# A change to a kernel

A Trainium2 kernel in raw Bass. Each change is traced through the code before it is run; then its result is given, and at the end why.

## The inputs

From the reference program:

~~~python
D_MODEL = 2048
BATCH = 1
SEQ = 256
DEPTH = 1
DEC_BATCH = 8
DEC_SEQ = 1
PAST_LEN = 2048
PAGE_SIZE = 128
N_MEM = 256
CHUNK = 128
GMLP_GROUPS = 6
GMLP_GROUP_DIM = 128
GMLP_WIDTH = GMLP_GROUPS * GMLP_GROUP_DIM
POOL_WINDOWS = (2, 4, 8, 16)
POOL_GROUPS = len(POOL_WINDOWS)
POOL_GROUP_DIM = 192
POOL_WIDTH = POOL_GROUPS * POOL_GROUP_DIM
POOL_STATE = max(POOL_WINDOWS) - 1
XA_HEADS = 4
XA_HEAD_DIM = 128
XA_WIDTH = XA_HEADS * XA_HEAD_DIM
N_BRANCHES = 3
IN_WIDTH = 2 * GMLP_WIDTH + POOL_WIDTH + XA_WIDTH + N_BRANCHES * D_MODEL
SPLITS = (GMLP_WIDTH, 2 * GMLP_WIDTH, 2 * GMLP_WIDTH + POOL_WIDTH,
          2 * GMLP_WIDTH + POOL_WIDTH + XA_WIDTH)
N_EXPERT_GROUPS = 4
EXPERTS_PER_GROUP = 8
N_EXPERTS = N_EXPERT_GROUPS * EXPERTS_PER_GROUP
TOP_K = 2
D_EXPERT = 512
EPS = 1e-6
kernel_name = "hybrid_gmlp_pool_memxattn_hmoe_step"
_drawn_inputs = setup_inputs
def setup_inputs(seed: int = 0) -> dict:
    key = jax.random.key(seed)
    ks = iter(jax.random.split(key, 48))
    f32 = jnp.float32
    def nrm(shape, scale):
        return jax.random.normal(next(ks), shape, f32) * scale
    def gain(shape):
        return 1.0 + 0.05 * jax.random.normal(next(ks), shape, f32)
    G, E = N_EXPERT_GROUPS, EXPERTS_PER_GROUP
    return {
        "x_prompt": nrm((BATCH, SEQ, D_MODEL), 1.0),
        "x_sample": nrm((DEC_BATCH, DEC_SEQ, D_MODEL), 1.0),
        "mem_prompt": nrm((BATCH, N_MEM, D_MODEL), 1.0),
        "cache_mem_k": nrm((DEPTH, DEC_BATCH, N_MEM, XA_HEADS, XA_HEAD_DIM), 1.0),
        "cache_mem_v": nrm((DEPTH, DEC_BATCH, N_MEM, XA_HEADS, XA_HEAD_DIM), 1.0),
        "state_pool": nrm((DEPTH, DEC_BATCH, POOL_STATE, POOL_WIDTH), 1.0),
        "g_mix": gain((DEPTH, D_MODEL)),
        "w_in": nrm((DEPTH, D_MODEL, IN_WIDTH), D_MODEL ** -0.5),
        "ln_v_g": gain((DEPTH, GMLP_WIDTH)),
        "ln_v_b": nrm((DEPTH, GMLP_WIDTH), 0.02),
        "w_s": nrm((DEPTH, GMLP_GROUPS, CHUNK, CHUNK), CHUNK ** -0.5),
        "b_s": gain((DEPTH, GMLP_GROUPS, CHUNK)),
        "w_pool": nrm((DEPTH, POOL_GROUPS, POOL_GROUP_DIM, POOL_GROUP_DIM), POOL_GROUP_DIM ** -0.5),
        "pool_scale": gain((DEPTH, POOL_WIDTH)),
        "g_mem": gain((DEPTH, D_MODEL)),
        "w_mkv": nrm((DEPTH, D_MODEL, 2 * XA_WIDTH), D_MODEL ** -0.5),
        "w_br_a": nrm((DEPTH, GMLP_WIDTH, D_MODEL), GMLP_WIDTH ** -0.5),
        "w_br_b": nrm((DEPTH, POOL_WIDTH, D_MODEL), POOL_WIDTH ** -0.5),
        "w_br_c": nrm((DEPTH, XA_WIDTH, D_MODEL), XA_WIDTH ** -0.5),
        "w_o": nrm((DEPTH, D_MODEL, D_MODEL), D_MODEL ** -0.5),
        "g_ffn": gain((DEPTH, D_MODEL)),
        "w_rg": nrm((DEPTH, D_MODEL, G), D_MODEL ** -0.5),
        "b_rg": nrm((DEPTH, G), 0.01),
        "w_re": nrm((DEPTH, G, D_MODEL, E), D_MODEL ** -0.5),
        "b_re": nrm((DEPTH, G, E), 0.01),
        "w_gate": nrm((DEPTH, G, E, D_MODEL, D_EXPERT), D_MODEL ** -0.5),
        "w_up": nrm((DEPTH, G, E, D_MODEL, D_EXPERT), D_MODEL ** -0.5),
        "w_down": nrm((DEPTH, G, E, D_EXPERT, D_MODEL), D_EXPERT ** -0.5),
        "g_final": gain((D_MODEL,)),
    }
def setup_inputs(seed=0):
    import zlib
    import numpy as np
    out = dict(_drawn_inputs(seed))
    spreads = {}
    factors = {'ln_v_b': 2.935, 'b_re': 8.39}
    for name, (base, spread) in spreads.items():
        noise = np.random.default_rng([zlib.crc32(name.encode()), seed]).standard_normal(out[name].shape)
        drawn = base * np.exp(spread * noise) if base else spread * noise
        out[name] = __import__('jax').numpy.asarray(drawn.astype(out[name].dtype))
    for name, factor in factors.items():
        out[name] = (out[name] * factor).astype(out[name].dtype)
    return out
~~~

## The kernel

This version passes the check below. Parts that the changes do not touch are left out, as marked.

~~~python
import concourse.bass as bass
from concourse import mybir
# ... lines 3 to 8 stand in the diff
AX = mybir.AxisListType
P = 128
D = 2048
KT = D // P
TP, TS = 256, 8
T = TP + TS
TILES = ((0, P), (P, P), (TP, TS))
NM = 256
NH, DH = 4, 128
GG = 6
# ... lines 19 to 23 left out
NG, NE = 4, 8
NX = NG * NE
DE = 512
EPS = 1e-6
SCALE = float(DH) ** -0.5
CAP = 32
EPR = 4
# ... lines 31 to 37 stand in the diff
PIECES = 2
Z_COLS = (768, 1024, 1280, 2304, 2560, 1536, 1792, 2048, 0, 256, 512)
GATE_COL = 2816
Z_V, Z_Q, Z_P, Z_U, Z_G = 8, 14, 18, 24, 30
# ... lines 42 to 44 left out
CPR = 24
CREDIT = 8
# ... lines 47 to 55 left out
JOINT, QUARTER = 4, 4
K_JOINT = KT - JOINT
_n = 0
def _span(count):
    global _n
    _n += count
    return _n - count
A_R = _span(1)
A_VR = _span(2)
A_RM = _span(1)
A_VN = _span(6)
A_SC, A_HO = [0] * NH, [0] * NH
A_SC[0] = _span(1)
A_SC[1] = _span(1)
A_SS = _span(1)
A_HO[0] = _span(1)
A_ST = _span(1)
A_SC[2] = _span(1)
A_HO[1] = _span(1)
A_SC[3] = _span(1)
A_SO = _span(1)
A_HO[2] = _span(1)
A_OT = _span(1)
A_HO[3] = _span(1)
A_MX = _span(5)
A_PL = _span(6)
A_O = _span(KT)
A_LT = _span(1)
A_POS = _span(1)
A_E = _n
AUX, TURN = 5, 4
# ... lines 87 to 93 stand in the diff
POOL_IN = ((0, 1), (0, 1, 2), (1, 2), (3, 4), (3, 4, 5), (4, 5))
N_PB = sum(len(ks) for ks in POOL_IN)
def branch_kernel(nc, io, outs):
    (x_prompt, x_sample, x_cols, mem_prompt, mem_cols, k_cols, cache_v, state_cols, gain_cols, dense_units, ln_v_g, ln_v_b,
# ... lines 98 to 100 left out
    with ctx:
        def sb(name, n, dt=F32):
            return ctx.enter_context(nc.sbuf_tensor(name, [P, n], dt))
        def sem(name):
            return ctx.enter_context(nc.semaphore(name))
        arena = -(-nc.sbuf_base // 32) * 32
        ring = sb("ring", 4 * CHUNK + P)
        x_all = sb("x_all", 3 * D)
        trunk = sb("trunk", 3 * KT * T)
        side = sb("side", 17424 + CHUNK)
        ident = sb("ident", P)
        small = sb("small", 304)
        npass_i = sb("npass_i", 1, I32)
        bank = [ctx.enter_context(nc.psum_tensor(f"bank{i}", [P, 512], F32)) for i in range(8)]
        def view(t, at, *dims):
            n = 1
            for d in dims:
                n *= d
            v = t[:, at:at + n]
            if len(dims) == 1:
                return v
            names = "abc"[:len(dims)]
            pat = f"p ({' '.join(names)}) -> p {' '.join(names)}"
            return v.rearrange(pat, **dict(zip(names, dims)))
# ... lines 125 to 135 left out
        at = 0
# ... lines 137 to 145 left out
        at = 4096
# ... lines 147 to 189 left out
        SIDE0 = TRUNK0 + 3 * KT * T
# ... lines 191 to 214 left out
        def weights(c, jj, first):
            return words(c, jj * (CHUNK // 2), (jj + 1) * (CHUNK // 2), first).rearrange("p (e n) -> p e n", e=EPR)
# ... lines 217 to 219 left out
        PwT = view(side, 3784, T)
        at = 2048
        beats = view(side, at, 192).rearrange("p (t i j) -> p t i j", t=3, i=NE)
# ... lines 223 to 241 stand in the diff
        at += 36
        r8 = [view(side, at + 24 * i, 3, NE) for i in range(6)]
        at += 144
        r1 = [view(side, at + 3 * i, 3) for i in range(12)]
        at += 36
        cut1, cut2 = view(side, at, NE), view(side, at + NE, NE)
        at += 2 * NE
        rev = view(side, at, NE)
        at += NE
# ... lines 251 to 254 left out
        npf = view(side, at, 2)
        at += 2
        assert at <= 3784, at
        at = 12288
        combx = view(side, at, 3, NX + EPR)
        comb = combx[:, :, 0:NX].rearrange("p t (g e) -> p t g e", g=NG)
        at += 108
        pos = view(side, at, 3, NX + EPR)
        at += 108
        cidx = view(side, at, CAP)
        at += CAP
        assert at <= 4096 + 2 * KT * T
        at = 12544 + 2 * CHUNK
        wr = view(side, at, KT, 36)
        lgb = view(side, at + 576, 36)
# ... lines 270 to 277 stand in the diff
        acc2 = view(trunk, 2 * CHUNK, 2, D)
        xgT = view(side, 0, KT, P)
        P01 = trunk[:, CHUNK + 3 * D + KT * P:].rearrange("p (t e c) -> p t e c", t=3, e=EPR)
        P01f = view(trunk, CHUNK + 3 * D + KT * P, 3, P)
        g_row = x_all[G0:G0 + 1, 2 * D:3 * D]
        g_sb = view(side, 2 * P, 1536)
        hrow = x_all.rearrange("p (t j c) -> p t j c", t=3, j=KT)
        def acc(t, c0, c1):
            return acc2[:, t, c0:c1] if t < 2 else x[S0:S0 + TS, 2, c0:c1]
# ... lines 287 to 312 left out
        state_in, router_in, gfin_in = sem("state_in"), sem("router_in"), sem("gfin_in")
# ... lines 314 to 316 left out
        aux_ready, aux_done = sem("aux_ready"), sem("aux_done")
        br_ready, merged = sem("br_ready"), sem("merged")
        id_ok, pool_chain, rc_ok = sem("id_ok"), sem("pool_chain"), sem("rc_ok")
# ... lines 320 to 327 left out
        sq_blk, h_var, h_sqrt, hsq_ready, rows_last, wr_ok, lt_ok, lgt_ready, hsq_done = (
            sem("sq_blk"), sem("h_var"), sem("h_sqrt"), sem("hsq_ready"), sem("rows_last"), sem("wr_ok"),
# ... lines 330 to 337 left out
        lg_exp_in, lg_exp = sem("lg_exp_in"), sem("lg_exp")
        acc_ready, x_zero = sem("acc_ready"), sem("x_zero")
        tri_ok, sel_ready, np_ready = sem("tri_ok"), sem("sel_ready"), sem("np_ready")
# ... lines 341 to 347 stand in the diff
        y_final, ya_final, fin_ready, fin_sq = (
            sem("y_final"), sem("ya_final"), sem("fin_ready"), sem("fin_sq"))
        def raw_count(n, g=0):
# ... lines 351 to 361 left out
        def unit_load(sp, m, b):
            sp.dma_start(raw[b].rearrange("p j c -> p (j c)").unsqueeze(1), units_v[:, m, :]).then_inc(raw_full[b], 16)
        block = ctx.enter_context(nc.Block())
        @block.sync
        def _(sp):
# ... lines 367 to 392 left out
            for n in range(5 - N_MKV, N_Z + 2):
                next_unit(N_MKV + n)
                if n in (2, 3):
# ... lines 396 to 398 left out
                    if n == 3:
                        sp.dma_start(wsT, w_s_cols).then_inc(const_in, 16)
                        sp.dma_start(bs, b_s[0].rearrange("(o g) i -> o g i", o=1).to_broadcast([P, GG, P])).then_inc(const_in, 16)
# ... lines 402 to 434 left out
                if n == 15:
                    values_load(2)
                    values_load(3)
                    sp.wait_ge(aux_ready, A_SS + 1)
# ... lines 439 to 475 left out
            for n in range(N_OUT - 6, N_OUT + 16):
                next_unit(N_MKV + n)
                if n == N_OUT - 6:
                    sp.wait_ge(aux_done, A_PL + 6)
                    sp.dma_start(wr, router_cols).then_inc(router_in, 16)
                    sp.dma_start(lgb[:, 0:NG], row(b_rg[0], P)).then_inc(router_in, 16)
                    sp.dma_start(lgb[:, NG:36], row(b_re[0].rearrange("g e -> (g e)"), P)).then_inc(router_in, 16)
# ... lines 483 to 486 left out
                if n >= N_OUT:
# ... lines 488 to 490 left out
                    if k >= 6 and k % 2 == 0:
                        sp.wait_ge(aux_ready, A_O + k - 4)
                        sp.wait_ge(lg_ready, k // 2 - 2)
                        residual(k - 2)
                    if k == 2:
                        sp.wait_ge(x_zero, 1)
                        sp.dma_start(g_row, g_final.rearrange("(o n) -> o n", o=1)).then_inc(gfin_in, 16)
                    if 3 <= k < 3 + 2 * len(EARLY) and k % 2:
                        first_load(EARLY[k // 2 - 1])
            sp.wait_ge(aux_ready, A_O + KT - 4)
# ... lines 501 to 519 left out
            sp.wait_ge(rows_last, 1)
            sp.dma_start(x[S0:S0 + TS, 2, :], x[0:TS, 2, :]).then_inc(acc2_in, 16)
            sp.wait_ge(np_ready, 1)
            npass = sp.value_load(npass_i[0:1, 0:1], min_val=1, max_val=9)
            def pair_after(q, p, base, of_round):
                if p is not None:
                    sp.wait_ge(e_used, base + (p + 1))
                pair_load(q, of_round)
            def ones_after(q, p, base, of_round):
                for i in range(2):
                    if p is not None:
                        sp.wait_ge(e_used, base + (p + i))
# ... lines 532 to 541 left out
            with sp.Fori(0, npass) as k:
# ... lines 543 to 554 left out
                with sp.If(k < npass - 1):
                    for q in range(5):
                        ones_after(q, AHEAD[q], last, slice(0, 1))
                    base = (k + 1) * (ROUNDS * CPR) + CREDIT
# ... lines 559 to 575 left out
            sp.dma_start(y_sample[:, 0, :], acc(2, 0, D)).then_inc(y_out, 16)
            sp.wait_ge(y_out, 80)
        @block.gpsimd
        def _(pool):
            nc.gpsimd.memset(ident[:, :], 0.0).then_inc(pool_chain, 1)
            pool.wait_ge(pool_chain, 1)
            nc.gpsimd.affine_select(out=ident[:, :], in_=ident[:, :], compare_op=ALU.not_equal, fill=1.0, base=0,
                                    pattern=[[-1, P]], channel_multiplier=1).then_inc(id_ok, 1)
            nc.gpsimd.memset(ones_0, 1.0).then_inc(ones_ok, 1)
            nc.gpsimd.memset(spread_g, 0.0).then_inc(spread_ok, 1)
            pool.wait_ge(spread_ok, 1)
            nc.gpsimd.memset(spread_g[G0:G0 + 1, :], 1.0).then_inc(spread_ok, 1)
            pool.wait_ge(spread_ok, 2)
# ... lines 589 to 591 left out
            nc.gpsimd.iota(rc, pattern=[[0, 4], [1, 16]], base=1, channel_multiplier=0,
                           allow_small_or_imprecise_dtypes=True).then_inc(rc_ok, 1)
            pool.wait_ge(const_in, 32)
            nc.gpsimd.affine_select(out=wsT, in_=wsT, compare_op=ALU.is_ge, fill=0.0, base=0,
                                    pattern=[[0, GG], [1, P]], channel_multiplier=-1).then_inc(wsT_ok, 1)
            pool.wait_ge(aux_ready, A_SO + 1)
            nc.gpsimd.memset(x[:, 2, :], 0.0).then_inc(x_zero, 1)
            pool.wait_ge(router_in, 48)
            nc.gpsimd.tensor_tensor(wr, wr, gffnr.unsqueeze(2).to_broadcast([P, KT, 36]), ALU.mult).then_inc(wr_ok, 1)
            pool.wait_ge(br_ready, 2 * N_GRP)
# ... lines 602 to 633 stand in the diff
                pool.wait_ge(pool_chain, steps[0])
            def over(a, n):
                return a.unsqueeze(2).to_broadcast([P, 3, n])
            pool.wait_ge(lg_exp, 2)
            step(G.tensor_tensor(r4[2][:, :, 0:2], gexp[:, :, 0:2], gexp[:, :, 2:4], ALU.add))
            step(G.tensor_tensor(gsum, r4[2][:, :, 0], r4[2][:, :, 1], ALU.add))
            step(G.tensor_scalar(den, dm, 1.0, None, ALU.add))
            step(G.tensor_tensor(den, den, gsum, ALU.mult))
            pool.nop().then_inc(den_ready, 1)
            step(G.tensor_tensor(e2, oh2, over(dm, NE), ALU.mult))
            step(G.tensor_tensor(esel, oh1, e2, ALU.add))
            pool.wait_ge(den_inverse, 1)
            step(G.tensor_tensor(esel, esel, over(den, NE), ALU.mult))
            for p1, t0, t1 in ((P, 0, 2), (TS, 2, 3)):
                n = t1 - t0
                hot = ohg[0:p1, t0:t1].unsqueeze(3).to_broadcast([p1, n, NG, NE])
                step(G.tensor_tensor(comb[0:p1, t0:t1], hot, esel[0:p1, t0:t1].unsqueeze(2).to_broadcast([p1, n, NG, NE]), ALU.mult))
            pool.wait_ge(p_step, 1)
            G.tensor_tensor(Pw, P01, combx[:, :, 0:EPR].unsqueeze(3).to_broadcast([P, 3, EPR, CAP]), ALU.mult).then_inc(p_ready, 1)
            G.tensor_copy(combx[:, :, NX:NX + EPR], combx[:, :, 0:EPR]).then_inc(comb_ok, 1)
        @block.scalar
        def _(act):
            act.dma_start(gains, gain_cols).then_inc(gcol_in, 16)
            chain = [0]
            def link(ins):
                chain[0] += 1
                ins.then_inc(act_chain, 1)
                act.wait_ge(act_chain, chain[0])
# ... lines 662 to 667 left out
            def split_hi(b, count, used):
                act.wait_ge(raw_full[b], count)
# ... lines 670 to 711 left out
            nc.scalar.activation(rx, ssx, ACT.Sqrt, scale=1.0 / D, bias=eps_col).then_inc(x_sqrt, 1)
# ... lines 713 to 722 left out
            def row_squares(k):
                act.wait_ge(aux_ready, A_O + k + 1)
# ... lines 725 to 744 left out
            def probs_columns(hd):
                act.wait_ge(ht_ready, hd + 1)
                if hd >= 2:
                    act.wait_ge(aux_ready, A_HO[hd - 2] + 1)
# ... lines 749 to 770 left out
            nc.scalar.activation(rm, ssm, ACT.Sqrt, scale=1.0 / D, bias=eps_col).then_inc(mem_sqrt, 1)
# ... lines 772 to 822 left out
            for u in range(JOINT - 2):
# ... lines 824 to 828 left out
            act.wait_ge(lt_ok, 1)
            nc.scalar.activation(lgT[64:64 + LG, :], bank[7][64:64 + LG, 0:T], ACT.Copy).then_inc(lgt_ready, 1)
            act.wait_ge(h_var, 1)
            nc.scalar.activation(rh, ssh, ACT.Sqrt, bias=eps_col).then_inc(h_sqrt, 1)
            act.wait_ge(x_zero, 1)
            for k in range(K_JOINT + 1, KT):
                act.wait_ge(aux_ready, A_O + k + 1)
                ps = bank[2 + (A_O + k + TURN) % AUX]
                nc.scalar.activation(x[0:TS, 2, k * P:(k + 1) * P], ps[0:TS, 2 * P:3 * P], ACT.Copy)
                ins = nc.scalar.activation(x[:, 0:2, k * P:(k + 1) * P], ps[:, 0:2 * P].rearrange("p (t c) -> p t c", t=2), ACT.Copy)
            ins.then_inc(rows_last, 1)
            act.wait_ge(lg_exp_in, 1)
            nc.scalar.activation(r4[0], r4[0], ACT.Exp).then_inc(lg_exp, 1)
            act.wait_ge(z_ready, Z_END)
# ... lines 843 to 849 left out
            with act.Fori(0, npass) as k:
                with act.Fori(0, ROUNDS) as r:
# ... lines 852 to 854 left out
                    for n in range(4):
# ... lines 856 to 861 left out
                        for t, (p0, p1, _, _) in enumerate(ACC):
# ... lines 863 to 867 left out
                            nc.scalar.activation(y[p0:p1, 1 - n % 2, :], acc(t, n * 512, (n + 1) * 512), ACT.Square,
                                                 scale=D ** -0.5, accum_out=ssh4[p0:p1, t, n:n + 1]).then_inc(sq_done, 1)
# ... lines 870 to 880 left out
            nc.scalar.activation(acc(2, 0, 1536), acc(2, 0, 1536), ACT.Copy, scale=rx[S0:S0 + TS, 2:3]).then_inc(ya_final, 1)
        @block.vector
        def _(dve):
            chain = [0]
            def link(ins):
                chain[0] += 1
                ins.then_inc(dve_chain, 1)
                dve.wait_ge(dve_chain, chain[0])
            def take(job):
                dve.wait_ge(aux_ready, job + 1)
# ... lines 891 to 895 left out
            V.memset(one_d, 1.0 / D).then_inc(pad_ok, 1)
# ... lines 897 to 911 left out
            def root_diag(root, i0, i1):
                link(V.reciprocal(r_all[:, i0:i1], r_all[:, i0:i1]))
                dve.wait_ge(id_ok, 1)
                for i in range(i0, i1):
                    V.tensor_scalar(diag[:, i, :], ident[:, :], r_all[:, i:i + 1], None, ALU.mult).then_inc(dg0_ready, 1)
# ... lines 917 to 959 left out
            V.tensor_tensor(dg[0:TS], ident[0:TS, 0:TS].unsqueeze(1).to_broadcast([TS, GG, TS]),
                            w00[0:TS, :].unsqueeze(2).to_broadcast([TS, GG, TS]), ALU.mult).then_inc(dg_ready, 1)
# ... lines 962 to 971 left out
            V.tensor_tensor(kT, kT, ps[:, 0:NM].unsqueeze(1).to_broadcast([P, NH, NM]), ALU.mult).then_inc(aux_done, 1)
            dve.wait_ge(aux_done, A_RM + 1)
            dve.nop().then_inc(kt_ready, 1)
# ... lines 975 to 1040 left out
            V.tensor_scalar(lvar, lvar, 1.0 / BW, EPS, ALU.mult, ALU.add).then_inc(ln_var, 1)
# ... lines 1042 to 1094 left out
            for t in range(2):
                for i in range(2):
                    ps, g0, n = take(A_MX + 2 * t + i), 4 * i, 4 - 2 * i
                    V.tensor_tensor(brT[:, g0:g0 + n, t * P:(t + 1) * P], ps[:, 0:n * P].rearrange("p (g i) -> p g i", g=n),
                                    bs[:, g0:g0 + n, :], ALU.add).then_inc(aux_done, 1)
            ps = take(A_MX + 4)
            V.tensor_tensor(brT[:, 0:GG, TP:T], ps[:, 0:GG * TS].rearrange("p (g t) -> p g t", g=GG),
                            bs[:, :, 0:1].to_broadcast([P, GG, TS]), ALU.add).then_inc(aux_done, 1)
# ... lines 1103 to 1116 left out
            dve.nop().then_inc(diff_ready, 1)
# ... lines 1118 to 1126 left out
            def merge(g, b):
# ... lines 1128 to 1135 left out
                V.tensor_tensor(gp[:, 3, :], gp[:, 0, :], gp[:, 1, :], ALU.add).then_inc(merge_step, 1)
                dve.wait_ge(merge_step, g * 12 + (6 * b + 4))
                V.tensor_tensor(gp[:, 0, :], gp[:, 3, :], gp[:, 2, :], ALU.add).then_inc(merge_step, 1)
# ... lines 1139 to 1163 left out
            def add_residual(k):
# ... lines 1165 to 1167 left out
                V.tensor_tensor(hcol[:, k % HRING, :], hcol[:, k % HRING, :], ps[:, 0:T], ALU.add).then_inc(z_done, 1)
# ... lines 1169 to 1181 left out
            link(V.tensor_reduce(ss_part, ssk[:, :, 0:KT - 1], AX.X, ALU.add))
            dve.wait_ge(lg_ready, KT // 2)
            dve.wait_ge(lt_ok, 1)
            V.tensor_copy(lgT[0:LG, :], bank[7][0:LG, 0:T]).then_inc(lgt_ready, 1)
            dve.wait_ge(hsq_done, 1)
            V.tensor_tensor(ssh, bank[0][:, 0:3], ss_part, ALU.add).then_inc(h_var, 1)
            dve.wait_ge(router_in, 48)
# ... lines 1189 to 1195 stand in the diff
                                             op0=ALU.mult, op1=ALU.add)
            link(ins)
            def over(a, n):
                return a.unsqueeze(2).to_broadcast([P, 3, n])
            def first_max(vals, n, m, eq, key, km, hot):
                link(V.tensor_reduce(m, vals, AX.X, ALU.max))
                link(V.tensor_tensor(eq, vals, over(m, n), ALU.is_equal))
                link(V.tensor_tensor(key, eq, rev[:, 0:n].unsqueeze(1).to_broadcast([P, 3, n]), ALU.mult))
                link(V.tensor_reduce(km, key, AX.X, ALU.max))
                link(V.tensor_tensor(hot, key, over(km, n), ALU.is_equal))
            gl = lg[:, :, 0:NG]
            gmax, km, gsum, m1, m2, dm, den, w1, w2 = r1[0], r1[1], r1[2], r1[3], r1[4], r1[5], r1[6], r1[7], r1[8]
            ohg = r4[1]
            first_max(gl, NG, gmax, r4[0], r4[2], km, ohg)
            V.tensor_tensor(r4[0], gl, over(gmax, NG), ALU.subtract).then_inc(lg_exp_in, 1)
            link(V.tensor_tensor(t32, lg[:, :, NG:36].rearrange("p t (g e) -> p t g e", g=NG),
                                 ohg.unsqueeze(3).to_broadcast([P, 3, NG, NE]), ALU.mult))
            esel, oh1, oh2, rank, e2, t8 = r8
            link(V.tensor_reduce(esel, t32.rearrange("p t g e -> p t e g"), AX.X, ALU.add))
            link(V.tensor_tensor(beats, esel.unsqueeze(2).to_broadcast([P, 3, NE, NE]),
                                 esel.unsqueeze(3).to_broadcast([P, 3, NE, NE]), ALU.is_ge))
            link(V.tensor_tensor(beats, beats, before_me.unsqueeze(1).to_broadcast([P, 3, NE, NE]), ALU.mult))
            link(V.tensor_tensor(duel, beats, beats.rearrange("p t i j -> p t j i"), ALU.subtract))
            link(V.tensor_reduce(rank, duel, AX.X, ALU.add))
            link(V.tensor_tensor(t8, rank, cut2.unsqueeze(1).to_broadcast([P, 3, NE]), ALU.is_lt))
            for p1, t0, t1 in ((P, 0, 2), (TS, 2, 3)):
                n = t1 - t0
                hot = ohg[0:p1, t0:t1].unsqueeze(3).to_broadcast([p1, n, NG, NE])
# ... lines 1224 to 1253 stand in the diff
            link(V.tensor_reduce(npf[:, 1:2], thr2, AX.X, ALU.add))
            V.tensor_copy(npass_i[:, :], npf[:, 1:2]).then_inc(np_ready, 1)
            def take_gather(q, base, job):
                dve.wait_ge(aux_ready, base + (A_E + job + 1))
                V.tensor_tensor(xgT[:, 2 * q:2 * q + 2, :], bank[7 - job % 2][:, 0:2 * P].rearrange("p (j t) -> p j t", j=2),
                                gffnr[:, 2 * q:2 * q + 2].unsqueeze(2).to_broadcast([P, 2, P]), ALU.mult).then_inc(aux_done, 1)
            link(V.tensor_scalar(pos[:, :, NX:NX + EPR], pos[:, :, 0:EPR], -float(CAP), None, ALU.add))
# ... lines 1261 to 1264 left out
            with dve.Fori(0, npass) as k:
                with dve.Fori(0, ROUNDS) as r:
                    it = k * ROUNDS + r
                    def add(n, job):
                        for t, (p0, p1, _, _) in enumerate(ACC):
                            dve.wait_ge(aux_ready, it * JPR + (A_E + job + t + 1))
                            xv = acc(t, n * 512, (n + 1) * 512)
                            V.tensor_tensor(xv, xv, bank[7 - (job + t) % 2][p0:p1, :], ALU.add).then_inc(aux_done, 1)
                    for q in range(1, 8):
# ... lines 1274 to 1276 left out
                        dve.wait_ge(aux_ready, it * JPR + (A_E + q + 1))
# ... lines 1278 to 1282 left out
                    dve.wait_ge(acc2_in, 16)
                    for t, (p0, p1, _, _) in enumerate(ACC):
                        dve.wait_ge(aux_ready, it * JPR + (A_E + JOB_LATE + t + 1))
                        V.tensor_copy(acc(t, 3 * 512, D), bank[2 + t][p0:p1, :]).then_inc(aux_done, 1)
# ... lines 1287 to 1293 stand in the diff
                        dve.wait_ge(g_ready, it * 4 + (q + 1))
                        V.tensor_copy(g_sb[:, q * 512:(q + 1) * 512], bank[6 + q % 2][:, :]).then_inc(g_taken, 1)
                    dve.wait_ge(silu_done, it + 1)
# ... lines 1297 to 1299 left out
                    dve.wait_ge(aux_ready, it * JPR + (A_E + JOB_H + 1))
# ... lines 1301 to 1303 left out
                    add(0, JOB_S[0])
                    add(1, JOB_S[1])
                    add(2, JOB_S[2])
                V.tensor_scalar(cidx, cidx, float(CAP), None, ALU.add).then_inc(cidx_step, 1)
                dve.wait_ge(cidx_step, k + 1)
            dve.wait_ge(sq_done, npass * (9 * ROUNDS) + 1)
            link(V.tensor_reduce(ss_most, ssh4[:, :, 0:3], AX.X, ALU.add))
            V.tensor_scalar(ss_most, ss_most, EPS, None, ALU.add).then_inc(f_var, 1)
# ... lines 1312 to 1316 left out
            def root(t):
                p0, p1, _, _ = ACC[t]
# ... lines 1319 to 1323 left out
            def scale_last(t):
                p0, p1, _, _ = ACC[t]
# ... lines 1326 to 1337 left out
        def _(pe):
            mm, tr = nc.tensor.matmul, nc.tensor.transpose
            def aux(job):
                if job >= AUX:
                    pe.wait_ge(aux_done, job - AUX + 1)
                return bank[2 + (job + TURN) % AUX]
# ... lines 1344 to 1359 left out
            def in_parts(signal, count):
                def rows(j):
                    if j % count == 0:
                        pe.wait_ge(signal, j // count + 1)
# ... lines 1364 to 1382 left out
            def spread(base, parts, jobs=1):
# ... lines 1384 to 1386 left out
                ins.then_inc(aux_ready, jobs)
            def scores(hd):
# ... lines 1389 to 1391 left out
                ins.then_inc(aux_ready, 1)
# ... lines 1393 to 1401 left out
            def head(hd):
# ... lines 1403 to 1406 left out
                ins.then_inc(aux_ready, 1)
# ... lines 1408 to 1435 left out
            for t, (t0, cnt) in enumerate(TILES):
                for i in range(2):
# ... lines 1438 to 1440 left out
                    ins.then_inc(aux_ready, 1)
# ... lines 1442 to 1450 left out
            sample_scores(ss, 6, TS).then_inc(aux_ready, 1)
# ... lines 1452 to 1460 left out
            ins.then_inc(aux_ready, 1)
# ... lines 1462 to 1470 left out
            sample_values(so, 6, TS).then_inc(aux_ready, 1)
# ... lines 1472 to 1477 left out
            tr(ps[:, 0:P], so_sb, ident[:, :]).then_inc(aux_ready, 1)
# ... lines 1479 to 1482 left out
            for t in range(2):
                for i in range(2):
# ... lines 1485 to 1488 left out
                    ins.then_inc(aux_ready, 1)
# ... lines 1490 to 1493 left out
            ins.then_inc(aux_ready, 1)
            for n in range(18, N_Z):
                blk(n)
            def pooled():
# ... lines 1498 to 1500 left out
                for k, ks in enumerate(POOL_IN):
# ... lines 1502 to 1505 left out
                    ins.then_inc(aux_ready, 1)
# ... lines 1507 to 1509 left out
            def branches(g):
                pe.wait_ge(br_split, 3)
                for b in range(2):
                    pe.wait_ge(merged, g * 2 + (b + 1))
                    for i, (k0, k1) in enumerate(((0, 6), (6, 12), (12, 16))):
# ... lines 1515 to 1522 left out
            with pe.Fori(1, N_GRP) as g:
                for u in range(6):
                    gates(g, u)
                branches(g)
            pe.wait_ge(merged, 2 * N_GRP)
            def out_rows(k):
                ps = aux(A_O + k)
                pe.wait_ge(z_done, Z_O + k + 1)
                for t, (t0, cnt) in enumerate(TILES):
                    ins = tr(ps[0:cnt, t * P:(t + 1) * P], hcol[:, k % HRING, t0:t0 + cnt], ident[:, :])
                ins.then_inc(aux_ready, 1)
            def logits(m):
                for i in range(2):
                    k = 2 * m + i
                    pe.wait_ge(z_done, Z_O + k + 1)
                    ins = mm(bank[7][64 * i:64 * i + LG, 0:T], wr[:, k, :], hcol[:, k % HRING, :], start=m == 0, stop=m == KT // 2 - 1)
                ins.then_inc(lg_ready, 1)
            def beside(k):
                def rows(j):
                    if k == 0 and j >= KT - 2:
                        pe.wait_ge(merged, 2 * N_GRP + j + 3 - KT)
                    if k and j == 8:
                        out_rows(k - 1)
# ... lines 1546 to 1552 left out
            for u in range(JOINT):
                b, lo = u % 2, lo_after(N_OUT + K_JOINT + u)
                for i in range(JOINT):
# ... lines 1556 to 1577 left out
                    if u == JOINT - 1 and i == 1:
                        out_rows(K_JOINT)
                    if u == JOINT - 1 and i == 2:
                        out_rows(K_JOINT + 1)
                        logits(K_JOINT // 2)
            def stay_busy(n, b=1):
                for _ in range(n):
                    mm(bank[b][:, 0:P], ident[:, :], ident[:, :], start=True, stop=True)
            pe.wait_ge(z_done, Z_O + KT - 1)
            stay_busy(2, 0)
            logits(KT // 2 - 1)
            pe.wait_ge(hsq_ready, 1)
            for t in (2, 0, 1):
# ... lines 1591 to 1631 stand in the diff
                for t in range(3):
                    n = TILES[t][1]
                    ins = mm(bank[b][:, 2 * P:2 * P + 1], P01f[0:n, t, :], rh[0:n, t:t + 1], start=t == 0, stop=t == 2)
                return ins
# ... lines 1636 to 1646 stand in the diff
                def eaux(q):
                    pe.wait_ge(aux_done, it * JPR + (A_E + q - 1))
                    return bank[7 - q % 2]
# ... lines 1650 to 1656 stand in the diff
                           stop=True).then_inc(aux_ready, 1)
                def last_columns(t):
                    cnt = ACC[t][3]
                    rows = acc2[:, t, 3 * 512:D] if t < 2 else x[:, 2, 3 * 512:D]
                    mm(bank[2 + t][0:cnt, :], ident[:, 0:cnt], rows, start=True, stop=False)
                def final_gain(q, b):
                    return mm(bank[b][:, :], spread_g, x[:, 2, q * 512:(q + 1) * 512], start=True, stop=True)
                def scatter(n):
                    for t, (_, _, t0, cnt) in enumerate(ACC):
# ... lines 1666 to 1668 left out
                        mm(ps[0:cnt, :], PwT[:, t0:t0 + cnt], y[:, n % 2, :], start=True, stop=True).then_inc(aux_ready, 1)
                for c in range(CPR):
                    if 1 <= c < 8:
# ... lines 1672 to 1676 left out
                        ins.then_inc(aux_ready, 1)
                    if c == 7:
                        scatter_late()
                    if c == 8:
# ... lines 1681 to 1684 left out
                        ins.then_inc(aux_ready, 1)
# ... lines 1686 to 1708 left out
                    if c == 16:
# ... lines 1710 to 1713 left out
                        ins.then_inc(aux_ready, 1)
# ... lines 1715 to 1721 left out
                    for jj in range(2):
# ... lines 1723 to 1727 left out
                        if jj and c == CPR - 1:
                            last_columns(2)
                            pe.wait_ge(half_full, it * 16 + 16)
# ... lines 1731 to 1746 left out
            for t, (_, _, t0, cnt) in enumerate(ACC):
                mm(bank[2 + t][0:cnt, :], PwT[:, t0:t0 + cnt], y[:, 1, :], start=False, stop=True).then_inc(fin_ready, 1)
# ... lines 1749 to 1826 left out
    arrays, ins, outs = {}, [], []
# ... lines 1828 to 1850 left out
~~~

## The check

Each version is built for the chip and then run in the instruction-level simulator with its race detector on. The run must end, and the outputs must be finite and agree with the reference within bounds. A version can fail by a data race, a semaphore race, a deadlock, NaN or inf, wrong values, a read of memory that it has not written, or a refusal by the build. The simulator fills memory that was never written with NaN and refuses most reads of bytes that still belong to an earlier tile.

## Change 1, to the kernel above

~~~diff
--- before.py
+++ after.py
@@ -3,6 +3,7 @@
 from contextlib import ExitStack
 F32 = mybir.dt.float32
 F32R = mybir.dt.float32r
+BF16 = mybir.dt.bfloat16
 I32 = mybir.dt.int32
 ALU = mybir.AluOpType
 ACT = mybir.ActivationFunctionType
@@ -31,7 +32,7 @@
 ROUNDS = NX // EPR
 CHUNK = 4096
 CC = CHUNK // KT
-FAR = 10000.0
+FAR = 16384
 N_MKV, N_Z, N_GRP = 8, 22, 8
 N_OUT = N_Z + 8 * N_GRP
 N_UNIT = N_MKV + N_OUT + KT
@@ -87,7 +88,8 @@
 JPR = 22
 BR_PARTS = ((12, 16), (0, 6), (6, 12))
 JOB_LATE, JOB_PW, JOB_H, JOB_NEXT, JOB_S = 8, 11, 12, 13, (14, 17, 20)
-S0, G0 = 32, 64
+S0, G0 = 96, 32
+KS = 65
 ACC = ((0, P, 0, P), (0, P, P, P), (S0, S0 + TS, TP - S0, S0 + TS))
 HRING = 4
 LG = 36
@@ -223,19 +225,17 @@
         at += 192
         duel = view(side, at, 192).rearrange("p (t i j) -> p t i j", t=3, i=NE)
         at += 192
-        far = view(side, at, 3, NX)
-        at += 3 * NX
         before_me = view(side, at, NE, NE)
         at += NE * NE
-        tri = view(side, at, P)
-        ones = view(side, at + P, P)
-        at += 2 * P
+        tri = nc.alloc_sbuf_tensor_at("tri", [P, P], BF16, offset=arena + 4 * (SIDE0 + at))
+        ones = nc.alloc_sbuf_tensor_at("ones", [P, P], BF16, offset=arena + 4 * (SIDE0 + at + P // 2))
+        sel4 = nc.alloc_sbuf_tensor_at("sel4", [P, P], BF16, offset=arena + 4 * (SIDE0 + at + P))
+        tri, ones, sel4 = tri[:, :], ones[:, :], sel4[:, :]
+        sel = sel4[:, 0:96].rearrange("p (t g e) -> p t g e", t=3, g=NG)
+        self_ = sel4[:, 0:96].rearrange("p (t x) -> p t x", t=3)
+        at += 3 * P // 2
         lg = view(side, at, 3, 36)
         at += 108
-        sel = side[:, at:at + 96].rearrange("p (t g e) -> p t g e", t=3, g=NG)
-        self_ = view(side, at, 3, NX)
-        sel4 = view(side, at, 4 * NX)
-        at += 4 * NX
         t32 = side[:, at:at + 96].rearrange("p (t g e) -> p t g e", t=3, g=NG)
         at += 96
         r4 = [view(side, at + 12 * i, 3, NG) for i in range(3)]
@@ -270,8 +270,6 @@
         Pw = side[:, at:at + 384].rearrange("p (t e c) -> p t e c", t=3, e=EPR)
         Pwf = view(side, at, 3, P)
         at += 616
-        shift = view(side, at, S0 + TS)
-        at += S0 + TS
         spread_g = view(side, at, P)
         at += P
         assert at <= 17424 + CHUNK, at
@@ -341,7 +339,8 @@
         e_used, p_ready, p_step, silu_done, h_ready, y_ready = (
             sem("e_used"), sem("p_ready"), sem("p_step"), sem("silu_done"), sem("h_ready"), sem("y_ready"))
         sq_done, f_var, f_sqrt, f_rms = sem("sq_done"), sem("f_var"), sem("f_sqrt"), sem("f_rms")
-        cidx_step, half_full, acc2_in, shift_ok, spread_ok = sem("cidx_step"), sem("half_full"), sem("acc2_in"), sem("shift_ok"), sem("spread_ok")
+        cidx_step, half_full, acc2_in, spread_ok = sem("cidx_step"), sem("half_full"), sem("acc2_in"), sem("spread_ok")
+        tot_ready, logit_ready = sem("tot_ready"), sem("logit_ready")
         g_ready, g_taken, half0_full = sem("g_ready"), sem("g_taken"), sem("half0_full")
         first_turned, first_taken = sem("first_turned"), sem("first_taken")
         even_turned, even_taken = sem("even_turned"), sem("even_taken")
@@ -602,32 +601,34 @@
             pool.wait_ge(merged, 2 + 2 * N_GRP)
             nc.gpsimd.memset(lgT, 0.0).then_inc(lt_ok, 1)
             nc.gpsimd.tensor_tensor(fold, ident[:, 0:LG], ident[:, 64:64 + LG], ALU.add).then_inc(lt_ok, 1)
-            nc.gpsimd.memset(shift[0:TS, 0:S0], 0.0).then_inc(shift_ok, 1)
-            nc.gpsimd.tensor_copy(shift[0:TS, S0:S0 + TS], ident[0:TS, 0:TS]).then_inc(shift_ok, 1)
             nc.gpsimd.memset(comb, 0.0).then_inc(tri_ok, 1)
             nc.gpsimd.memset(sel4, 0.0).then_inc(tri_ok, 1)
             nc.gpsimd.iota(cut2, pattern=[[1, NE]], base=2 - (NE - 1), channel_multiplier=0,
                            allow_small_or_imprecise_dtypes=True).then_inc(tri_ok, 1)
             nc.gpsimd.iota(cut1, pattern=[[1, NE]], base=1 - (NE - 1), channel_multiplier=0,
                            allow_small_or_imprecise_dtypes=True).then_inc(tri_ok, 1)
-            nc.gpsimd.iota(cidx, pattern=[[1, CAP]], base=0, channel_multiplier=0,
+            nc.gpsimd.iota(cidx, pattern=[[1, CAP]], base=-FAR, channel_multiplier=0,
                            allow_small_or_imprecise_dtypes=True).then_inc(tri_ok, 1)
             nc.gpsimd.iota(rev, pattern=[[-1, NE]], base=NE, channel_multiplier=0,
                            allow_small_or_imprecise_dtypes=True).then_inc(tri_ok, 1)
             nc.gpsimd.iota(thr, pattern=[[CAP, 9]], base=0, channel_multiplier=0,
                            allow_small_or_imprecise_dtypes=True).then_inc(tri_ok, 1)
             nc.gpsimd.memset(ones, 1.0).then_inc(pool_chain, 1)
-            pool.wait_ge(pool_chain, 2)
+            nc.gpsimd.memset(before_me, 1.0).then_inc(pool_chain, 1)
+            pool.wait_ge(pool_chain, 3)
             nc.gpsimd.affine_select(out=tri, in_=ones, compare_op=ALU.is_gt, fill=0.0, base=0,
-                                    pattern=[[1, P]], channel_multiplier=-1).then_inc(tri_ok, 1)
+                                    pattern=[[1, P]], channel_multiplier=-1).then_inc(pool_chain, 1)
+            pool.wait_ge(pool_chain, 4)
+            nc.gpsimd.affine_select(out=tri, in_=tri, compare_op=ALU.not_equal, fill=-float(FAR), base=0,
+                                    pattern=[[-1, P]], channel_multiplier=1).then_inc(tri_ok, 1)
             nc.gpsimd.memset(PwT, 0.0).then_inc(y_ready, 1)
-            nc.gpsimd.affine_select(out=before_me, in_=ones[:, 0:NE * NE].rearrange("p (i j) -> p i j", i=NE),
+            nc.gpsimd.affine_select(out=before_me, in_=before_me,
                                     compare_op=ALU.is_gt, fill=0.0, base=0, pattern=[[1, NE], [-1, NE]],
                                     channel_multiplier=0).then_inc(tri_ok, 1)
             G = nc.gpsimd
             gexp, ohg, gsum, dm, den = r4[0], r4[1], r1[2], r1[5], r1[6]
             esel, oh1, oh2, _, e2, _ = r8
-            steps = [2]
+            steps = [4]
             def step(ins):
                 steps[0] += 1
                 ins.then_inc(pool_chain, 1)
@@ -1189,7 +1190,7 @@
             dve.wait_ge(tri_ok, 9)
             dve.wait_ge(h_sqrt, 1)
             link(V.reciprocal(rh, rh))
-            dve.wait_ge(aux_ready, A_LT + 1)
+            dve.wait_ge(logit_ready, 1)
             ps = bank[2 + (A_LT + TURN) % AUX]
             for t in range(3):
                 ins = V.scalar_tensor_tensor(out=lg[:, t, :], in0=ps[:, t * LG:(t + 1) * LG], scalar=rh[:, t:t + 1], in1=lgb,
@@ -1224,30 +1225,30 @@
                 V.tensor_tensor(sel[0:p1, t0:t1], hot, t8[0:p1, t0:t1].unsqueeze(2).to_broadcast([p1, n, NG, NE]),
                                 ALU.mult).then_inc(sel_ready, 1)
             dve.wait_ge(sel_ready, 2)
-            link(V.tensor_scalar(far, self_, -FAR, FAR, ALU.mult, ALU.add))
             link(V.tensor_tensor(oh1, rank, cut1.unsqueeze(1).to_broadcast([P, 3, NE]), ALU.is_lt))
             link(V.tensor_tensor(oh2, t8, oh1, ALU.subtract))
             link(V.tensor_tensor(e2, oh1, esel, ALU.mult))
             link(V.tensor_reduce(m1, e2, AX.X, ALU.add))
             link(V.tensor_tensor(e2, oh2, esel, ALU.mult))
             dve.wait_ge(rows_last, 1)
-            for _ in range(JOINT):
-                dve.nop().then_inc(aux_done, 1)
+            dve.nop().then_inc(aux_done, JOINT)
             ps = take(A_POS)
-            link(V.tensor_tensor(pos[:, :, 0:NX], far, ps[:, 0:96].rearrange("p (t x) -> p t x", t=3), ALU.add))
-            def slot_hot(e0, count):
-                V.tensor_tensor(P01, pos[:, :, e0].unsqueeze(3).to_broadcast([P, 3, EPR, CAP]),
+            ps_pos = ps[:, 0:96].rearrange("p (t x) -> p t x", t=3)
+            def slot_hot(places, count):
+                V.tensor_tensor(P01, places.unsqueeze(3).to_broadcast([P, 3, EPR, CAP]),
                                 cidx.unsqueeze(1).unsqueeze(1).to_broadcast([P, 3, EPR, CAP]), ALU.is_equal).then_inc(p_step, 1)
                 dve.wait_ge(p_step, count)
             def slot_weights(e0):
                 V.tensor_tensor(Pw, P01, combx[:, :, e0].unsqueeze(3).to_broadcast([P, 3, EPR, CAP]), ALU.mult).then_inc(p_ready, 1)
-            slot_hot(slice(0, EPR), 1)
+            slot_hot(ps_pos[:, :, 0:EPR], 1)
             link(V.tensor_reduce(m2, e2, AX.X, ALU.add))
             V.tensor_tensor(dm, m2, m1, ALU.subtract).then_inc(lg_exp_in, 1)
             for jj, (b, signal, count) in enumerate(((7, first_turned, 1), (5, aux_ready, A_E + 1))):
                 dve.wait_ge(signal, count)
                 V.tensor_scalar(xgT[:, jj, :], bank[b][:, 0:P], gffnr[:, jj:jj + 1], None, ALU.mult).then_inc(first_taken, 1)
+            link(V.tensor_copy(pos[:, :, 0:NX], ps_pos))
             dve.nop().then_inc(aux_done, 1)
+            dve.wait_ge(tot_ready, 1)
             V.tensor_reduce(npf[:, 0:1], ps[:, 96:128], AX.X, ALU.max).then_inc(aux_done, 1)
             dve.wait_ge(aux_done, A_E + 1)
             link(V.tensor_scalar(thr2, thr, npf[:, 0:1], None, ALU.is_lt))
@@ -1287,7 +1288,7 @@
                     dve.wait_ge(aux_ready, it * JPR + (A_E + JOB_PW + 1))
                     V.tensor_copy(PwT, bank[7 - JOB_PW % 2][:, 0:T]).then_inc(aux_done, 1)
                     dve.wait_ge(p_ready, 1)
-                    slot_hot(bass.ds(r * EPR + EPR, EPR), it + 2)
+                    slot_hot(pos[:, :, bass.ds(r * EPR + EPR, EPR)], it + 2)
                     dve.wait_ge(comb_ok, 1)
                     slot_weights(bass.ds(r * EPR + EPR, EPR))
                     for q in range(3):
@@ -1591,41 +1592,41 @@
                 t0, cnt = TILES[t]
                 ins = mm(bank[0][0:cnt, t:t + 1], h_squares[:, t0:t0 + cnt], one_d, start=True, stop=True)
             ins.then_inc(hsq_done, 1)
-            out_rows(KT - 1)
             ps = aux(A_LT)
             pe.wait_ge(lgt_ready, 2)
             pe.wait_ge(lt_ok, 2)
             for t, (t0, cnt) in enumerate(TILES):
                 ins = mm(ps[0:cnt, t * LG:(t + 1) * LG], lgT[0:64 + LG, t0:t0 + cnt], fold[0:64 + LG, :], start=True, stop=True)
-            ins.then_inc(aux_ready, 1)
-            stay_busy(3)
-            pe.wait_ge(rows_last, 1)
-            for t in range(2):
-                mm(bank[2 + t][:, :], ident[:, :], x[:, t, 3 * 512:D], start=True, stop=True)
-            pe.wait_ge(shift_ok, 2)
-            mm(bank[4][0:S0 + TS, :], shift[0:TS, :], x[0:TS, 2, 3 * 512:D], start=True, stop=True)
-            stay_busy(3)
+            ins.then_inc(logit_ready, 1)
+            out_rows(KT - 1)
+            pe.nop().then_inc(aux_ready, 1)
+            stay_busy(24)
             pe.wait_ge(sel_ready, 2)
             pe.wait_ge(tri_ok, 9)
             ps = aux(A_POS)
-            mm(ps[:, 0:4 * NX], tri, sel4, start=True, stop=False)
+            mm(ps[:, 0:3 * NX], tri, sel4[:, 0:3 * NX], start=True, stop=False)
+            for u in range(2):
+                ins = mm(ps[:, (u + 1) * NX:3 * NX].rearrange("p (t x) -> p t x", x=NX), ones,
+                         self_[:, u, :].unsqueeze(1).to_broadcast([P, 2 - u, NX]), start=False, stop=u == 1)
+            ins.then_inc(aux_ready, 1)
             for u in range(3):
-                ins = mm(ps[:, (u + 1) * NX:4 * NX].rearrange("p (t x) -> p t x", x=NX), ones,
-                         self_[:, u, :].unsqueeze(1).to_broadcast([P, 3 - u, NX]), start=False, stop=u == 2)
-            ins.then_inc(aux_ready, 1)
-            stay_busy(4)
+                ins = mm(ps[:, 3 * NX:4 * NX], ones, self_[:, u, :], start=u == 0, stop=u == 2)
+            ins.then_inc(tot_ready, 1)
+            stay_busy(6)
+            pe.wait_ge(rows_last, 1)
+            pe.wait_ge(gfin_in, 16)
             def gather(q, base, job):
                 pe.wait_ge(aux_done, base + (A_E + job - 1))
                 ps = bank[7 - job % 2]
                 for jj in range(2):
                     for t in range(3):
-                        n = TILES[t][1]
+                        n = (P, P, KS)[t]
                         ins = mm(ps[:, jj * P:(jj + 1) * P], hrow[0:n, t, 2 * q + jj, :], P01f[0:n, t, :],
                                  start=t == 0, stop=t == 2)
                 ins.then_inc(aux_ready, 1)
             def gather_row(j, b):
                 for t in range(3):
-                    n = TILES[t][1]
+                    n = (P, P, KS)[t]
                     ins = mm(bank[b][:, 0:P], hrow[0:n, t, j, :], P01f[0:n, t, :], start=t == 0, stop=t == 2)
                 return ins
             def gather_roots(b):
@@ -1636,11 +1637,10 @@
             pe.wait_ge(p_step, 1)
             for jj, (b, signal) in enumerate(((7, first_turned), (5, aux_ready))):
                 for t in range(3):
-                    n = TILES[t][1]
+                    n = (P, P, KS)[t]
                     ins = mm(bank[b][:, 0:P], hrow[0:n, t, jj, :], P01f[0:n, t, :], start=t == 0, stop=t == 2)
                 ins.then_inc(signal, 1)
             pe.wait_ge(spread_ok, 2)
-            pe.wait_ge(gfin_in, 16)
             pe.wait_ge(half0_full, 48)
             pe.wait_ge(first_taken, 1)
             def expert_round(it, first):
@@ -1650,7 +1650,9 @@
                 def scatter_late():
                     pe.wait_ge(y_ready, it * 4 + 1)
                     if first:
-                        mm(bank[1][:, 0:P], ident[:, :], ident[:, :], start=True, stop=True).then_inc(aux_ready, 3)
+                        pe.wait_ge(acc2_in, 16)
+                        for t, (_, _, _, cnt) in enumerate(ACC):
+                            mm(bank[2 + t][0:cnt, :], ident[:, 0:cnt], x[:, t, 3 * 512:D], start=True, stop=True).then_inc(aux_ready, 1)
                         return
                     for t, (_, _, t0, cnt) in enumerate(ACC):
                         mm(bank[2 + t][0:cnt, :], PwT[:, t0:t0 + cnt], y[:, 1, :], start=False,
~~~

### Trace

1. Hunks in order.
- `BF16` is added. `FAR` becomes the integer 16384. `S0, G0` go from 32, 64 to 96, 32, and `KS = 65` is new.
- `far`, the fp32 `tri`, `ones`, `sel4` and `shift` go. `tri`, `ones` and `sel4` become bf16 tensors at fixed offsets, and `spread_g` moves 40 words down.
- `shift_ok` goes; `tot_ready` and `logit_ready` arrive.
- Pool: `cidx` base is -FAR, `before_me` has its own memset, `tri` gets a diagonal select, and `steps` starts at 4.
- DVE: logits wait on `logit_ready`, a single nop adds 4 to `aux_done`, `slot_hot` reads PSUM directly, the `pos` copy comes later, and the maximum waits on `tot_ready`.
- PE: `out_rows(KT - 1)` follows the logits, a nop increments `aux_ready`, the position and total matmuls are split, gathers contract over 65 rows, and the first `scatter_late` fills banks 2 to 4.

2. Space. `far`, `tri`, `ones` and `sel4` took 96+256+128 = 480 words; the bf16 block takes 3*128/2 = 192. The offsets `at`, `at + 64`, `at + 128` words are disjoint 256-byte rows. The region shrinks, so `assert at <= 3784` is safer than before.

3. Is the arithmetic exact? The first select makes `tri[p,i]` 1 for i > p; the second puts -16384 on the diagonal. Both are bf16 values. A selected token gets -16384 plus its rank, an unselected one a count >= 0. `cidx` runs from -16384 to -16353 in pass 0 and rises by 32 a pass for at most 9 passes, so it stays far below zero. Unselected tokens never match. PSUM sums below 2^24 are exact.

4. Pool counts. `pool_chain`: ident 1, `ones` and `before_me` make 3, the first `tri` select 4, and `steps = [4]` makes the next step wait for 5. `tri_ok`: comb, sel4, cut2, cut1, cidx, rev, thr, tri, before_me = 9, which meets `wait_ge(tri_ok, 9)`. The in-place selects follow the waits for 3 and 4.

5. Sample rows. `ACC[2]` is (96, 104, 160, 104); `PwT[:, 160:264]` puts tokens 256 to 263 on output partitions 96 to 103. Those starts are quadrant starts, and 264 = T. The copy into `x[96:104]` does not touch gather rows 0 to 64. Do the extra rows 8 to 64 spoil the gather? `x[:, 2, :]` was zeroed and row 32 holds finite gain; `sel4` is zero there, so positions are >= 0 and `P01` is zero. `pe.wait_ge(gfin_in, 16)` precedes the first gather, so row 32 is not read during its DMA.

6. Jobs: A_O = 33, A_LT = 49, A_POS = 50, A_E = 51. Banks are 2 + (job+4)%5: out row 15 (job 48) is bank 4, A_LT bank 5, A_POS bank 6. `aux(A_POS)` needs `aux_done >= 46`. Before the new nop the count is 45; `dve.nop().then_inc(aux_done, JOINT)` makes it 49. That nop needs `rows_last`, hence ACT, hence `out_rows(15)`, which PE issues before `aux(A_POS)`. There is no cycle. A later nop gives 50 and the reduce 51.

7. The PE nop. `out_rows(KT - 1)` takes `aux_ready` from 48 to 49, then `pe.nop().then_inc(aux_ready, 1)` makes 50. ACT at k = 15 waits for 49. Can the nop supply that value? The Trainium skill's PSUM page says a nop is a sequencer instruction, whose increment can fire while an earlier matmul is in flight, and nothing waits between them. On that rule ACT could read bank 4 before the transposes land. This is a possible semaphore race, depending on how the simulator treats a nop; it stays open.

8. Position block. PE issues the `tri` matmul into `ps[:, 0:96]`, then `ones` into 32:96 and 64:96, and increments `aux_ready` to 51. With no wait it goes on to
`ins = mm(ps[:, 3 * NX:4 * NX], ones, self_[:, u, :], start=u == 0, stop=u == 2)` three times, then `tot_ready`. The `start` clears written-bits only and the first group has ended, so the values stand.

9. Who reads bank 6 meanwhile? DVE's `take(A_POS)` waits for `aux_ready >= 51`, then `slot_hot(ps_pos[:, :, 0:EPR], 1)` reads bank 6 on all 128 partitions. `tot_ready` is awaited only later, before the reduce. Thus the slot read and the three total matmuls have no order. The bytes differ (columns 0 to 95 against 96 to 127), but bank and all four quadrants coincide. The skill's PSUM page says that a TensorE write and a VectorE read in one bank and quadrant collide, disjoint columns included. Before the change one `aux_ready` followed every matmul of this bank, so the read was ordered. Could something else close it? The waits between are on `rows_last` and `aux_ready` only, both satisfiable before the totals finish. The `pos` copy precedes `tot_ready` too. This does not close.

10. Remaining places. The logits in bank 5 are read under `logit_ready` while PE writes bank 4, so the banks differ. The first `scatter_late` waits on `acc2_in`, and PE passed `rows_last` earlier, so banks 2 to 4 are free and `x[96:104]` has landed. Its three increments equal the old 3. `eaux(1)` would return bank 6 after `aux_done >= 51`, which is the reduce. `slot_hot` has one PSUM input, which is legal. What else lived early at the new `spread_g` address lies in omitted lines.

11. Weighing. The arithmetic, rows and counts hold. Two ordering faults remain: the unordered same-bank accesses of step 9, present on every schedule as a missing order, and the nop of step 7, which depends on the nop's modelling. The nop comes earlier in time, but the bank overlap is more certain. The forecast is a PSUM bank conflict on bank 6 between `slot_hot` and the totals; a pass is possible if the detector compares bytes only and keeps nops in order.

Verdict before the run: it fails with a data race (chance of passing: 44 in 100).

### Result

The version failed with a semaphore race.

~~~text
SemaphoreRace: Activation (I-1307) waits for semaphore $153 aux_ready >= 49, which can be met by PE (I-6171) (incremented it to 49) and also by PE (I-6172) (incremented it to 50): on hardware the wait may pass after either.
~~~

## Trying a fix

Step 7 found it: Activation's wait for `aux_ready >= 49` counts `out_rows(KT - 1)`, but the unordered PE nop (I-6172) can also meet it. Its unit must ride on a completing matmul; the position block's serves. Step 9's bank 6 overlap needs `p_step` before the totals and `tot_ready` before the `pos` copy.

~~~diff
--- before.py
+++ after.py
@@ -1247,7 +1247,7 @@
                 dve.wait_ge(signal, count)
                 V.tensor_scalar(xgT[:, jj, :], bank[b][:, 0:P], gffnr[:, jj:jj + 1], None, ALU.mult).then_inc(first_taken, 1)
+            dve.wait_ge(tot_ready, 1)
             link(V.tensor_copy(pos[:, :, 0:NX], ps_pos))
             dve.nop().then_inc(aux_done, 1)
-            dve.wait_ge(tot_ready, 1)
             V.tensor_reduce(npf[:, 0:1], ps[:, 96:128], AX.X, ALU.max).then_inc(aux_done, 1)
             dve.wait_ge(aux_done, A_E + 1)
@@ -1600,5 +1600,4 @@
             ins.then_inc(logit_ready, 1)
             out_rows(KT - 1)
-            pe.nop().then_inc(aux_ready, 1)
             stay_busy(24)
             pe.wait_ge(sel_ready, 2)
@@ -1609,5 +1608,6 @@
                 ins = mm(ps[:, (u + 1) * NX:3 * NX].rearrange("p (t x) -> p t x", x=NX), ones,
                          self_[:, u, :].unsqueeze(1).to_broadcast([P, 2 - u, NX]), start=False, stop=u == 1)
-            ins.then_inc(aux_ready, 1)
+            ins.then_inc(aux_ready, 2)
+            pe.wait_ge(p_step, 1)
             for u in range(3):
                 ins = mm(ps[:, 3 * NX:4 * NX], ones, self_[:, u, :], start=u == 0, stop=u == 2)
~~~

The count now goes from 49 to 51 on a matmul that completes after the transposes, so only ordered increments can meet the wait for 49. The later totals stay early enough for DVE, and `p_step` needs nothing from them, so no cycle appears. A left-out line that waits for 50 would wait longer, until the position block, and would deadlock if that block depends on what follows the wait. The main risk is a second fault that the first report hid, likely in reused space or in the first round; a pass is favoured. Chance of passing: 69 in 100.

The patched version passed the check.

The run confirms that the patch clears the report; it was not run on a chip, and no run tested the `p_step` and `tot_ready` moves alone. The wait for `p_step` gives up the overlap of the totals and `slot_hot`. "must ride on a completing matmul" is too narrow: a drain would serve. "needs" is too narrow for `p_step`, since totals in another free bank would do, and false for `tot_ready`: before the `pos` copy DVE waits for `first_turned`, which PE raises on a matmul after the totals, so the copy was already behind them. The nop before the reduce supplies the `aux_done` 51 that `eaux(1)` awaits, as it did before the change; whether another wait keeps PE behind the reduce lies in left-out lines.

## Why change 1 failed

The deciding rule, from the Trainium skill's PSUM page, is that a sequencer nop's increment follows only the dispatch of earlier engine instructions, not their completion.

Before the change, the increment after out row 15 sat on the logits matmul. Matmuls complete in program order, so ACT's wait was safe. A chip could be harmed: stale rows, or a collision of the ACT read with the transpose writes in bank 4.

The trace in hindsight. Step 11 went wrong. Step 7 had quoted the nop, the waited value 49 and the rule that decides the case, then left it open "depending on how the simulator treats a nop". Step 11 ranked the bank overlap above it as "more certain". The printed code has no wait between the transposes and the nop, so that ordering is missing on every schedule too.

Step 9 was sound as a hazard for `slot_hot`, though the actual overlap depends on timing and the message does not report it. It was wrong to count the `pos` copy in: that copy precedes the wait for `tot_ready`, but it follows the wait for `first_turned`, and matmuls complete in program order. In the patched version PE waits for `p_step` before the totals, so the read of `slot_hot` and the totals no longer share bank 6 unordered.

Step 6 is right about the job numbers, the banks and the threshold of 46, but its running counts of `aux_done` are one too low. DVE waits for `aux_done` at `A_E + 1` = 52 directly after the reduce, so the reduce gives 52, the single nop before it 51, and the nop of 4 gives 50, from 46 before it. With the counts of step 6 that wait would not pass. Step 10 repeats the slip: `aux_done` 51 is reached at the nop before the reduce, so a wait for 51 alone would not order PE behind the reduce's read of bank 6. Left-out lines may order it. Step 11's "counts hold" is therefore not earned either.

To carry over. When a bare `nop` increments a semaphore that engine instructions also count up, check every wait that counts an earlier increment. Unless the nop is ordered after that wait, or after the completion of the instructions whose increments the wait counts, its increment, if large enough, can stand in for one of theirs that the waiting engine does not already know complete.
